# A change to a kernel

A Trainium2 kernel in raw Bass. Each change is traced through the code before it is run; then its result is given, and at the end why.

## The inputs

From the reference program:

~~~python
D_MODEL = 1024
BATCH = 1
SEQ = 1024
DEPTH = 2
CHUNK = 64
BRANCH_WIDTH = D_MODEL // 2
N_BRANCHES = 4
HEAD_DIM = 64
N_Q_HEADS = BRANCH_WIDTH // HEAD_DIM
N_KV_HEADS = 2
Q_PER_KV = N_Q_HEADS // N_KV_HEADS
KV_WIDTH = N_KV_HEADS * HEAD_DIM
WINDOW = 128
WINDOW_CHUNKS = WINDOW // CHUNK
ROPE_THETA = 10000.0
POOL_WINDOWS = (2, 4, 8, 16)
N_POOL_GROUPS = len(POOL_WINDOWS)
POOL_GROUP = BRANCH_WIDTH // N_POOL_GROUPS
SGU_CHUNK = 128
N_SGU_GROUPS = 4
SGU_GROUP = BRANCH_WIDTH // N_SGU_GROUPS
CONV_WIDTH = 31
EPS = 1e-6
_SIZES = (
    BRANCH_WIDTH, KV_WIDTH, KV_WIDTH, BRANCH_WIDTH,
    BRANCH_WIDTH, BRANCH_WIDTH,
    BRANCH_WIDTH, BRANCH_WIDTH, BRANCH_WIDTH,
    BRANCH_WIDTH, BRANCH_WIDTH, BRANCH_WIDTH,
    N_BRANCHES * D_MODEL,
)
IN_WIDTH = int(sum(_SIZES))
SPLIT_POINTS = tuple(int(v) for v in np.cumsum(_SIZES)[:-1])
kernel_name = "hybrid_parallel_gated_streaming_block"
_drawn_inputs = setup_inputs
def setup_inputs(seed: int = 0) -> dict:
    key = jax.random.key(seed)
    ks = jax.random.split(key, 20)
    f32 = jnp.float32
    nrm = lambda k, shape, s: jax.random.normal(k, shape, f32) * s
    L, W = DEPTH, BRANCH_WIDTH
    return {
        "x": nrm(ks[0], (BATCH, SEQ, D_MODEL), 1.0),
        "norm_g": 1.0 + nrm(ks[1], (L, D_MODEL), 0.05),
        "w_in": nrm(ks[2], (L, D_MODEL, IN_WIDTH), D_MODEL ** -0.5),
        "q_norm_g": 1.0 + nrm(ks[3], (L, HEAD_DIM), 0.05),
        "k_norm_g": 1.0 + nrm(ks[4], (L, HEAD_DIM), 0.05),
        "attn_sinks": nrm(ks[5], (L, N_Q_HEADS), 0.5),
        "pool_mix": nrm(ks[6], (L, N_POOL_GROUPS, POOL_GROUP, POOL_GROUP), POOL_GROUP ** -0.5),
        "pool_scale": 1.0 + nrm(ks[7], (L, W), 0.1),
        "sgu_ln_g": 1.0 + nrm(ks[8], (L, W), 0.05),
        "sgu_ln_b": nrm(ks[9], (L, W), 0.02),
        "sgu_w": nrm(ks[10], (L, N_SGU_GROUPS, SGU_CHUNK, SGU_CHUNK), SGU_CHUNK ** -0.5),
        "sgu_b": 1.0 + nrm(ks[11], (L, N_SGU_GROUPS, SGU_CHUNK), 0.1),
        "conv_w": nrm(ks[12], (L, CONV_WIDTH, W), CONV_WIDTH ** -0.5),
        "conv_b": nrm(ks[13], (L, W), 0.02),
        "conv_ln_g": 1.0 + nrm(ks[14], (L, W), 0.05),
        "conv_ln_b": nrm(ks[15], (L, W), 0.02),
        "w_branch": nrm(ks[16], (L, N_BRANCHES, W, D_MODEL), W ** -0.5),
        "w_out": nrm(ks[17], (L, D_MODEL, D_MODEL), D_MODEL ** -0.5),
    }
def setup_inputs(seed=0):
    import zlib
    import numpy as np
    out = dict(_drawn_inputs(seed))
    spreads = {}
    factors = {'q_norm_g': 8.0,
     'k_norm_g': 8.0,
     'attn_sinks': 8.0,
     'sgu_ln_g': 3.358,
     'sgu_ln_b': 7.84,
     'conv_b': 5.627,
     'conv_ln_g': 3.896,
     'conv_ln_b': 8.0}
    for name, (base, spread) in spreads.items():
        noise = np.random.default_rng([zlib.crc32(name.encode()), seed]).standard_normal(out[name].shape)
        drawn = base * np.exp(spread * noise) if base else spread * noise
        out[name] = __import__('jax').numpy.asarray(drawn.astype(out[name].dtype))
    for name, factor in factors.items():
        out[name] = (out[name] * factor).astype(out[name].dtype)
    return out
~~~

## The kernel

This version passes the check below. Parts that the changes do not touch are left out, as marked.

~~~python
from contextlib import ExitStack
import concourse.bass as bass
from concourse import mybir
from concourse.alu_op_type import AluOpType as ALU
F32 = mybir.dt.float32
F32R = mybir.dt.float32r
ACT = mybir.ActivationFunctionType
AX = mybir.AxisListType
P = 128
LAYERS = 2
D = 1024
SEQ = 1024
W = 512
HD = 64
CHUNK = 64
# ... lines 16 to 19 left out
HALF = 512
# ... lines 21 to 23 left out
POOL_W = (2, 4, 8, 16)
POOL_PAD = 16
PW = POOL_PAD + SEQ
EPS = 1e-6
SCALE = HD ** -0.5
NEG = -1e30
UK = 4
# ... lines 31 to 37 stand in the diff
C_CLG = C_CB + WT
C_CLB = C_CLG + WT
C_PS = C_CLB + WT
C_SG = C_PS + WT
C_SB = C_SG + WT
C_SINK = C_SB + WT
# ... lines 44 to 51 left out
STAGES = (("Q", 2), ("U", 2), ("ZC", 2), ("MC", 4), ("GLU", 4), ("ZA", 2), ("MA", 4), ("P", 2), ("ZB", 2), ("MB", 4),
          ("ZD", 2), ("MD", 4), ("O", 4))
MERGES = ("MC", "MA", "MB", "MD")
GATES = ("ZC", "ZA", "ZB", "ZD")
PROD = ("p1", "p6", "p5", "p7", "p2", "p3", "p4")
BLOCKS = ("B11", "B12", "B22", "B21")
BANK_OF = {"p1": "a", "p6": "b", "p5": "c", "p7": "d", "p2": "a", "p3": "c", "p4": "d",
           "B11": "b", "B12": "a", "B22": "c", "B21": "d"}
TAKEN_BEFORE = {"p1": 0, "p6": 0, "p5": 0, "p7": 0, "p2": 1, "p3": 1, "p4": 1,
                "B11": 1, "B12": 2, "B22": 2, "B21": 2}
TAKES = {"U": (2, 2, 2, 2), "GLU": (2, 1, 3, 3), "P": (2, 1, 2, 2), "Q": (2, 1, 2, 2), "O": (2, 2, 2, 2)}
TAKES.update({st: (3, 2, 3, 3) for st in MERGES}, **{st: (2, 2, 3, 3) for st in GATES})
SQUASHED = {"U": 0, "Q": 0, "P": 0, "GLU": 1, "O": 0}
SQUASHED.update({st: 3 for st in MERGES}, **{st: 4 for st in GATES})
FIRST_OUT = ("w11", "w21", "w12", "w22")
FIRST_BANK = {(0, 0): "b", (0, 1): "a", (1, 0): "d", (1, 1): "c"}
def blocks(st, i):
    return ("B11", "B21", "B12", "B22") if (st, i) == ("MD", 3) else BLOCKS
def schedule():
    unit, form, step, last, freed, bank, squashed, sums = {}, {}, {}, {}, {}, {}, {}, {}
# ... lines 72 to 79 left out
    for name, n in STAGES:
        merge = name in MERGES
        for i in range(n):
            bank[name, i], squashed[name, i], sums[name, i] = dict(count), n_sq, n_sum
            for q in ("w11", "w21", "w22", "w12") + (("bA", "bB") if merge else ()):
                unit[name, i, q] = len(unit)
            if (name, i) == ("O", 0):
# ... lines 87 to 94 left out
            for q in PROD + (("bA", "bB") if merge else ()):
                form[name, i, q] = len(form)
            for q in PROD + (blocks(name, i) if merge else ()):
                step[name, i, q] = len(step)
            for q in PROD:
                last[form[name, i, q]] = step[name, i, q]
            freed[unit[name, i, "w11"]] = form[name, i, "p5"]
            freed[unit[name, i, "w21"]] = form[name, i, "p7"]
            freed[unit[name, i, "w12"]] = form[name, i, "p2"]
            freed[unit[name, i, "w22"]] = form[name, i, "p4"]
# ... lines 105 to 113 left out
    return unit, form, step, last, freed, bank, count, squashed, n_sq, sums, n_sum
UNIT, FORM, STEP, LAST, FREED, BANK, BANK_N, SQ, SQ_N, SUM, SUM_N = schedule()
UNITS, FORMS, STEPS = len(UNIT), len(FORM), len(STEP)
CONV_GLU, CONV_ZA, CONV_MA, CONV_P, CONV_ZB = 10, 6, 16, 6, 2
def hybrid_block(nc, x, wstream, cols, rows, sgu_wt, pool_mix, rope, ident_in, edge_in, x_rows, out):
    ctx = ExitStack()
    with ctx:
        cursor = [(nc.sbuf_base + 31) // 32 * 32]
        def place(name, shape, dt, at=None):
# ... lines 123 to 130 left out
        def sem(name):
            return ctx.enter_context(nc.semaphore(name))
        fhi = [place(f"fhi{s}", [P, UK, HALF], F32R) for s in range(7)]
        flo = [place(f"flo{s}", [P, UK, HALF], F32R) for s in range(7)]
# ... lines 135 to 137 left out
        OPERAND = {"p1": S_B11, "p6": S_F6, "p5": S_F5, "p2": S_B21, "p7": S_F7, "p3": S_B22, "p4": S_F4}
# ... lines 139 to 211 left out
        st = place("st", [P, 8, 8], F32)
# ... lines 213 to 215 left out
        allp = place("allp", [P, LAYERS, C_N], F32)
# ... lines 217 to 223 left out
        acc = ctx.enter_context(nc.psum_tensor("acc", [P, 2, SEQ], F32))
        aux = ctx.enter_context(nc.psum_tensor("aux", [P, 2, SEQ], F32))
        BANK_AP = dict(a=acc[:, 0, 0:HALF], b=acc[:, 0, HALF:SEQ], c=acc[:, 1, 0:HALF], d=acc[:, 1, HALF:SEQ])
        qd = nc.dram_tensor("qd", (P, WT, SEQ), F32).ap()
        rd = nc.dram_tensor("rd", (LAYERS, TT, P), F32).ap()
# ... lines 229 to 244 left out
        q_loaded = [sem(f"q_loaded{i}") for i in range(2)]
        o_stored = [sem(f"o_stored{i}") for i in range(2)]
        o_loaded = sem("o_loaded")
        m_stored = [sem(f"m_stored{i}") for i in range(4)]
        m_added = [sem(f"m_added{i}") for i in range(4)]
        m_loaded = [sem(f"m_loaded{i}") for i in range(4)]
# ... lines 251 to 256 stand in the diff
        lo_made = sem("lo_made")
        step_done = sem("step_done")
        taken = {k: sem(f"taken_{k}") for k in "abcd"}
        squashed = sem("squashed")
        xsq_ready = sem("xsq_ready")
        xsq_added = sem("xsq_added")
# ... lines 263 to 331 left out
        X_DONE = [(0, 0), (0, 1), (1, 0), (1, 1)]
        for i in range(1, 4):
            X_DONE += [(2 * i + 1, 1), (2 * i, 0), (2 * i, 1), (2 * i + 1, 0)]
# ... lines 335 to 340 left out
        def begins_sum(n):
            return X_DONE[n] in ((0, 0), (0, 1))
# ... lines 343 to 346 left out
        FORM_SRC = {"B11": (x11, S_B11), "B22": (x22, S_B22), "B21": (x21, S_B21), "F5": (x11, S_F5),
# ... lines 348 to 363 left out
        def stepped(L, *key):
            return L * STEPS + STEP[key] + 1
        def split(L, *key):
            return L * FORMS + FORM[key] + 1
        def bank_n(L, bank, key, k=0):
            return L * BANK_N[bank] + BANK[key][bank] + k
# ... lines 370 to 384 left out
        def x_block(k, t):
            return XQ[k // UK, t][:, k % UK, :]
# ... lines 387 to 415 left out
        def _(sp):
            def load_unit(L, *key):
                u = L * UNITS + UNIT[key]
                if u >= RAWS:
                    before = u - RAWS
                    sp.wait_ge(lo_made, before // UNITS * FORMS + FREED[before % UNITS] + 1)
                sp.dma_start(raw[:, u % RAWS, :], wstream[u]).then_inc(raw_loaded[u % RAWS], 16)
# ... lines 423 to 426 left out
            def store_blocks(L, st, i):
                for n, q in enumerate(BLOCKS):
                    bank = BANK_OF[q]
                    sp.wait_ge(taken[bank], bank_n(L, bank, (st, i), {"B11": 2, "B12": 3, "B22": 3, "B21": 3}[q]))
                    r, t = PLACE[q]
                    sp.dma_start(md[2 * i + r, t], prev[:, n, :]).then_inc(m_stored[n], 16)
            def store_q(L, i):
                sp.wait_ge(roped, 3 * L + 2 + i)
# ... lines 435 to 439 left out
            def load_q(L, m):
                for p in range(2):
                    sp.wait_ge(q_stored[p], 16 * 8 * (L + 1))
                if m >= 2:
                    sp.wait_ge(scored, L * TT + m - 1)
# ... lines 445 to 447 left out
            def store_o(L, m):
                sp.wait_ge(o_ready, L * TT + m + 1)
                sp.dma_start(od[m], ost[:, m % 2, :, :].rearrange("p j c -> p (j c)")).then_inc(o_stored[m % 2], 16)
            def load_x(k):
                for t in (1, 0):
                    sp.dma_start(x_block(k, t), x[k * P:(k + 1) * P, t * HALF:(t + 1) * HALF]
                                 ).then_inc(x_first if (k, t) == (0, 1) else x_loaded[k], 16)
                    if (k, t) == (0, 1):
                        load_unit(0, "VS", 0)
                        sp.dma_start(allp[:], cols).then_inc(cols_loaded, 16)
                if k:
                    load_unit(0, "VS", k)
            def load_row(t):
                if t >= 4:
                    sp.wait_ge(rows_squared, t - 3)
# ... lines 463 to 468 left out
            load_rows(sp, 0)
            sp.wait_ge(norms_stored, 16)
            sp.dma_start(spreads[:], rd[0:1].rearrange("o t p -> o (t p)").partition_broadcast(P)
                         ).then_inc(spread_loaded, 16)
            for L in range(LAYERS):
# ... lines 474 to 478 left out
                if L == 0:
                    sp.dma_start(ident[:], ident_in).then_inc(ident_loaded, 16)
# ... lines 481 to 498 left out
                for i in range(4):
# ... lines 500 to 508 left out
                    if i == 3:
                        sp.wait_ge(step_done, stepped(L, "MC", 3, "B21"))
                        for p in range(2):
                            sp.wait_ge(o_stored[p], 16 * 4 * (L + 1))
                        for m in range(TT):
                            sp.dma_start(oc[:, :, m * P:(m + 1) * P], od[m].rearrange("p (j c) -> p j c", j=WT)
# ... lines 515 to 520 left out
                sp.wait_ge(pv_done, L * TT + TT)
                sp.dma_start(edge[:], edge_in).then_inc(edge_loaded, 16)
                for i in range(2):
                    if i == 0:
                        sp.wait_ge(taken["d"], bank_n(L, "d", ("MA", 2), 3))
                    else:
                        sp.wait_ge(taken["b"], bank_n(L, "b", ("MA", 3), 2))
                    sp.dma_start(pmix[i][:], pool_mix[L, 1 - i]).then_inc(mix_loaded[i], 16)
# ... lines 529 to 535 left out
                for i in range(4):
                    if i == 1:
                        sp.wait_ge(gated, first_gated(L, "ZD"))
                        for bank in "bcd":
                            sp.wait_ge(taken[bank], bank_n(L, bank, ("MD", 0)))
                        for n in range(4):
                            sp.wait_ge(m_added[n], 16 * adds_before(L, "MD"))
                        for d in range(6):
                            for t in range(2):
                                sp.dma_start(merged_block(d, t), md[d, t]).then_inc(mx_loaded[d], 16)
                        for n, q in enumerate(BLOCKS):
                            r, t = PLACE[q]
                            sp.dma_start(prev[:, n, :], md[6 + r, t]).then_inc(m_loaded[n], 16)
                    load_pair(L, "MD", i)
                load_pair(L, "O", 0)
                load_pair(L, "O", 1)
                sp.wait_ge(step_done, stepped(L, "MD", 3, "B22"))
                src = x if L == 0 else out
                if L:
                    for p in range(2):
                        sp.wait_ge(x_stored[p], 16 * KT * L)
                for i in range(4):
                    if i > 1:
                        load_pair(L, "O", i)
                    for k in ((0, 1), (2, 3), (4, 5), (6, 7))[i]:
# ... lines 561 to 566 stand in the diff
                u = L * UNITS + UNIT[key]
                if key[0] == "P":
                    pool.wait_ge(folded, folded_n(L, *key[1:]))
                else:
                    pool.wait_ge(raw_loaded[u % RAWS], 16 * (u // RAWS + 1))
                return raw[:, u % RAWS, :]
# ... lines 573 to 581 left out
            def add_block(L, st, i, q):
                n = BLOCKS.index(q)
                bank = BANK_OF[q]
                pool.wait_ge(taken[bank], bank_n(L, bank, (st, i), {"B11": 2, "B12": 3, "B22": 3, "B21": 3}[q]))
                if (st, i) == ("MA", 0):
                    pool.wait_ge(m_stored[n], 16 * 4 * (L + 1))
                elif i == 0:
# ... lines 589 to 595 left out
            for L in range(LAYERS):
# ... lines 597 to 601 left out
                for st, n in STAGES:
                    for i in range(n):
                        if (st, i) == ("O", 0):
# ... lines 605 to 623 left out
                        low(L, w21, st, i, "p7")
# ... lines 625 to 631 left out
                        low(L, w22, st, i, "p4")
# ... lines 633 to 637 left out
        def _(pe):
            def three(dst, hi, lo, slot, kt0, first, last, cols=slice(0, HALF), resumed=False, half=None):
                for k in range(UK):
                    if half and k == UK // 2:
                        half()
                    wh = whi[:, slot, k * P:(k + 1) * P]
                    wl = wlo[:, slot, k * P:(k + 1) * P]
                    for n, (w, m) in enumerate(((wh, hi), (wh, lo), (wl, hi))):
                        mm = nc.tensor.matmul(dst, w, m[:, kt0 + k, cols], start=first and k == 0 and n == 0,
                                              stop=last and k == UK - 1 and n == 2, skip_group_check=resumed)
                return mm
            def pair(L, st, i, between=None):
                between = between or {}
                for q in PROD + (blocks(st, i) if st in MERGES else ()):
                    if q in between:
                        between[q]()
                    bank = BANK_OF[q]
                    name = {"B11": "bA", "B12": "bA", "B22": "bB", "B21": "bB"}.get(q, q)
                    slot = (L * FORMS + FORM[st, i, name]) % SLOTS
                    half = None
                    if (st, i) == ("Q", 0):
                        if q == "p1":
                            pe.wait_ge(form_ready, form_n(L, RESTS, "B22", 1))
                        pe.wait_ge(form_ready, form_n(L, RESTS, NEEDS[q], 0))
                        def half(q=q):
                            pe.wait_ge(form_ready, form_n(L, RESTS, NEEDS[q], 1))
                        pe.wait_ge(vs_taken, 8 * L + (6 if bank in "ab" else 8))
                    if (st, i) == ("O", 1) and q in ("p6", "p5", "p7", "p4"):
# ... lines 666 to 672 stand in the diff
                    else:
                        t = PLACE[q][1]
                        if q == "B11":
                            pe.wait_ge(gated, first_gated(L, "Z" + st[1]))
                        mm = three(BANK_AP[bank], bhi, blo, slot, 0, True, True, slice(t * HALF, (t + 1) * HALF))
                    mm.then_inc(step_done, 1)
            def token_major(L):
                for k in range(KT):
# ... lines 681 to 685 left out
                    for n_tile, (kx, tile) in enumerate(work):
# ... lines 687 to 694 left out
                        slot = (L * FORMS + FORM["VS", kx]) % SLOTS
                        s = X_SLOT[kx // UK, tile // 4]
                        at = slice(tile % 4 * P, (tile % 4 + 1) * P)
                        for m, (h, w) in enumerate(((fhi, whi), (flo, whi), (fhi, wlo))):
                            mm = nc.tensor.matmul(tile_bank(tile), h[s][:, kx % UK, at], w[:, slot, :],
                                                  start=kx == 0 and m == 0, stop=kx == KT - 1 and m == 2)
                        if k == KT - 1 and n_tile == 3:
                            mm.then_inc(half_done, 1)
                        if tile == 3:
                            mm.then_inc(step_done, 1)
            def keys_values(L):
                for k in range(4):
                    pe.wait_ge(lo_made, split(L, "KV", k))
                    slot = (L * FORMS + FORM["KV", k]) % SLOTS
                    for tile in range(TT):
                        if k == 0 and tile % 4 == 0:
                            pe.wait_ge(vs_taken, 8 * L + 2 + tile // 2)
                        for e in range(2):
                            kx = 2 * k + e
                            s = X_SLOT[kx // UK, tile // 4]
                            at = slice(tile % 4 * P, (tile % 4 + 1) * P)
                            w_at = slice(e * 2 * P, (e + 1) * 2 * P)
                            for m, (h, w) in enumerate(((fhi, whi), (flo, whi), (fhi, wlo))):
                                mm = nc.tensor.matmul(kv_bank(tile), h[s][:, kx % UK, at], w[:, slot, w_at],
                                                      start=kx == 0 and m == 0 and tile % 2 == 0,
                                                      stop=kx == KT - 1 and m == 2, skip_group_check=True)
                    mm.then_inc(step_done, 1)
            def token_sums(L):
                pe.wait_ge(taken["d"], L * BANK_N["d"])
                pe.wait_ge(xsq_added, 2 * (KT - 1))
                for n in range(TT):
                    mm = nc.tensor.matmul(acc[:, 1, HALF + n:HALF + n + 1], sumsq[:, n * P:(n + 1) * P],
                                          ones[:, 0:1], start=True, stop=True)
                mm.then_inc(tok_summed, 1)
# ... lines 729 to 734 left out
            def turn_k(L):
                pe.wait_ge(ident_loaded, 16)
                pe.wait_ge(kv_taken, 16 * (L + 1))
                for t in range(TT):
                    mm = nc.tensor.transpose(aux[:, 0, t * P:(t + 1) * P], krow[:, t, :], ident[:])
                mm.then_inc(turned, 1)
            def sgu_mix(L, groups):
# ... lines 742 to 748 left out
                for g in groups:
                    for n in range(TT):
                        mm = nc.tensor.matmul(aux[:, g % 2, n * P:(n + 1) * P], vs[g // 2][:, g % 2, n, :],
                                              sgt[:, g, :], start=True, stop=True)
                    mm.then_inc(sgu_mixed, 1)
            def head_sums(L, n):
# ... lines 755 to 760 left out
                for t in range(2):
                    at = slice(t * HALF, (t + 1) * HALF)
                    nc.tensor.matmul(aux[:, n % 2, at], block_ones[:], sqh[n][:, at], start=True, stop=False)
                    mm = nc.tensor.matmul(aux[:, n % 2, at], block_ones[:], tmp_r[n][:, at], start=False, stop=True)
                mm.then_inc(qk_summed, 1)
            def scores(L, m):
# ... lines 767 to 773 left out
                for e in range(2):
                    for jp in range(2):
                        n = 2 * e + jp
                        for g in range(2):
                            rows_g = slice(g * HD, (g + 1) * HD)
                            keys = ks[rows_g, :] if e == 0 else kt[rows_g, m * P:(m + 1) * P]
                            mm = nc.tensor.matmul(aux[:, 0, g * HALF + n * P:g * HALF + (n + 1) * P],
                                                  qs[rows_g, m % 2, e, 2 * jp:2 * jp + 2, :],
                                                  keys, start=True, stop=True)
                mm.then_inc(scored, 1)
            def turn_probs(L, m):
# ... lines 785 to 787 left out
                for n in range(8):
                    mm = nc.tensor.transpose(aux[:, 1, n * P:(n + 1) * P], prob[:, n, :], ident[:])
                mm.then_inc(p_turned, 1)
            def weigh_values(L, m):
                pe.wait_ge(pt_ready, L * TT + m + 1)
                for e in range(2):
                    for g in range(2):
                        n = 4 * g + 2 * e
                        v = vst[:, m % 2, g * HD:(g + 1) * HD] if e == 0 else vt[:, m, g * HD:(g + 1) * HD]
                        mm = nc.tensor.matmul(aux[g * HD:(g + 1) * HD, 1, e * 4 * CHUNK:(e + 1) * 4 * CHUNK], v,
                                              probt[:, n:n + 2, :], start=True, stop=True)
                mm.then_inc(pv_done, 1)
            def fold(L, i, names):
                pe.wait_ge(mix_loaded[i], 16 * (L + 1))
                for q in names:
# ... lines 803 to 808 left out
                    for k in range(UK):
                        mm = nc.tensor.matmul(aux[:, 0, at + k * P:at + (k + 1) * P],
                                              raw[:, u % RAWS, k * P:(k + 1) * P],
                                              pmix[i][:, int(q in ("w21", "w22")), :], start=True, stop=True)
                    mm.then_inc(fold_done, 1)
            def conv_ones(done):
                for t in range(2):
                    at = slice(t * HALF, (t + 1) * HALF)
                    nc.tensor.matmul(aux[:, 0, at], ones_r[:], csum_hi[:, at], start=True, stop=False)
                    mm = nc.tensor.matmul(aux[:, 0, at], ones_r[:], csum_lo[:, at], start=False, stop=True)
                mm.then_inc(done, 1)
# ... lines 820 to 827 left out
            def first_out(L):
                for q in FIRST_OUT:
                    half, tile = {"w11": (0, 0), "w21": (0, 1), "w12": (1, 0), "w22": (1, 1)}[q]
                    pe.wait_ge(lo_made, split(L, "O", 0, q))
                    slot = (L * FORMS + FORM["O", 0, q]) % SLOTS
                    for t in range(2):
# ... lines 834 to 836 left out
                        bank = FIRST_BANK[tile, t]
                        if half == 0:
                            pe.wait_ge(taken[bank], bank_n(L, bank, ("O", 0)))
                        s = MIX_SLOT[operand[t]]
                        three(BANK_AP[bank], fhi[s], flo[s], slot, 0, half == 0, half == 1).then_inc(step_done, 1)
# ... lines 842 to 889 left out
        def _(act):
            def copy(dst, src):
                return nc.scalar.activation(dst, src, ACT.Copy)
            def high(f):
# ... lines 894 to 897 left out
                if f >= SLOTS:
                    old = f - SLOTS
                    act.wait_ge(step_done, old // FORMS * STEPS + LAST[old % FORMS] + 1)
                name = key[-1]
                if name in ("p6", "p5", "p7", "p3"):
                    act.wait_ge(sums_made, sum_n(L, key[0], key[1], {"p5": 1, "p6": 2, "p7": 3, "p3": 4}[name]))
# ... lines 904 to 965 left out
            def form_rounded(L, *parts):
                for q, n in parts:
                    src, slot = FORM_SRC[q]
                    if q in ("F5", "F6"):
                        act.wait_ge(step_done, stepped(L, "KV", 1))
                    elif q in ("F7", "B21"):
                        act.wait_ge(step_done, stepped(L, "KV", 2 + n))
                    else:
                        act.wait_ge(step_done, stepped(L, "VS", 3))
# ... lines 975 to 979 left out
                    copy(fhi[slot][:, at, :], src[:, at, :]).then_inc(form_hi, 1)
            def begin_pair(L, st, i, after=None):
                act.wait_ge(step_done, stepped(L, st, i, "p1"))
# ... lines 983 to 987 left out
            def squash(L, st, i, q, func):
                bank, k, buf = {"C22": ("d", 1, y1[:]), "C12": ("c", 2, v1[:]), "C21": ("d", 2, xs_of(st, i))}[q]
                if st not in MERGES:
                    buf = BANK_AP[{"C22": "b", "C12": "c", "C21": "d"}[q]]
                act.wait_ge(taken[bank], bank_n(L, bank, (st, i), k))
                nc.scalar.activation(buf, buf, func).then_inc(squashed, 1)
            def squash_first(L, st, i, func):
                act.wait_ge(step_done, stepped(L, st, i, "p2"))
                if st == "GLU" and i:
                    act.wait_ge(taken["d"], bank_n(L, "d", (st, i)))
# ... lines 998 to 1001 left out
            def branch_rounded(L, st, i, q, src):
                r, t = {"C11": (0, 0), "C22": (1, 1), "C12": (0, 1), "C21": (1, 0)}[q]
                if q == "C11":
                    act.wait_ge(taken["a"], bank_n(L, "a", (st, i), 2))
# ... lines 1006 to 1081 left out
            def take_kv(L, c):
                act.wait_ge(rms_turned, 16 * (L + 1))
                act.wait_ge(step_done, stepped(L, "KV", 3))
# ... lines 1085 to 1090 left out
            def square_a(L, n):
                if n:
                    st, i = QK_AT[n]
                    act.wait_ge(taken["a"], bank_n(L, "a", (st, i), 2))
                    act.wait_ge(taken["c"], bank_n(L, "c", (st, i), 2))
# ... lines 1096 to 1102 left out
            def square_b(L, n):
                st, i = QK_AT[n]
                act.wait_ge(taken["d"], bank_n(L, "d", (st, i), 2))
# ... lines 1106 to 1144 left out
            def mix_rounded(L, q, ds):
                if q == "F4":
                    act.wait_ge(step_done, stepped(L, "O", 0, "w21", 1))
                else:
                    act.wait_ge(step_done, stepped(L, "MD", 3, SLOT_LEFT[q]))
                for e in ds:
                    if q[0] == "F":
                        act.wait_ge(mix_formed, L * len(MIX_FORMS) + MIX_FORMS.index((q, e)) + 1)
                    else:
                        d, t = mix_src(q, e)
                        b = {(0, 0): "B11", (0, 1): "B12", (1, 1): "B22", (1, 0): "B21"}[d % 2, t]
                        bank = BANK_OF[b]
                        act.wait_ge(taken[bank], bank_n(L, bank, ("MD", d // 2), 2 if b == "B11" else 3))
                    copy(fhi[MIX_SLOT[q]][:, e, :], mix_part(q, e)).then_inc(mix_hi, 1)
# ... lines 1159 to 1179 left out
            for L in range(LAYERS):
# ... lines 1181 to 1201 left out
                act.wait_ge(step_done, stepped(L, "VS", 7))
# ... lines 1203 to 1218 left out
                def plain_pair(st, i, first=None, after=None):
                    begin_pair(L, st, i, after)
                    for q in ("p7", "p2", "p3", "p4"):
                        if q == "p2" and first:
                            act.wait_ge(step_done, stepped(L, st, i, "p2"))
# ... lines 1224 to 1235 left out
                plain_pair("Q", 1, first_of(qlo[1]), {
                    "p1": lambda: (square_a(L, 1), square_b(L, 1)),
                    "p6": lambda: (sgu_scales(), inverse_root(L, 0)),
                    "p7": lambda: (square_high(L, 1), swap_k(L)),
                    "p3": lambda: load_rope(L), "p4": lambda: normal_vsb(L)})
# ... lines 1241 to 1248 left out
                for i in range(4):
                    begin_pair(L, "GLU", i)
                    next_high(L, "GLU", i, "p7")
# ... lines 1252 to 1255 left out
                    next_high(L, "GLU", i, "p4")
# ... lines 1257 to 1262 left out
                for i in range(2):
                    def first(i=i):
                        copy(pt[tile_of("P", i, 0)][:, POOL_PAD:POOL_PAD + HALF], BANK_AP["a"]).then_inc(taken["a"], 1)
                    plain_pair("P", i, first, None if i else {
                        "p5": lambda L=L: take_folded(L, 1, ("w11", "w21")),
                        "p7": lambda L=L: take_folded(L, 1, ("w22", "w12"))})
# ... lines 1269 to 1305 left out
                merge_pair(L, "MD", 3, {"p1": lambda: mixes(("B11", range(4))),
                                        "p7": lambda: mixes(("F5", range(4))),
                                        "p2": lambda: mixes(("B21", (0, 1))),
                                        "p3": lambda: mixes(("B22", (0, 1))),
                                        "C21": lambda: mixes(("B12", range(4))),
                                        "bA": lambda: mixes(("B21", (2, 3)), ("B22", (2,)))})
# ... lines 1312 to 1317 stand in the diff
                def square_x(*ns):
                    if L + 1 < LAYERS:
                        for n in ns:
                            if n == 0:
                                act.wait_ge(mix_ready, mix_n(L, "F7", 3))
                            x_squared(n, x_block(*X_DONE[n]))
# ... lines 1324 to 1327 left out
                next_high(L, "O", 0, "w11")
                mixes(("F7", range(4)), ("F6", range(4)))
                next_high(L, "O", 0, "w21")
                store_x(0)
                next_high(L, "O", 0, "w12")
                store_x(1)
                store_x(2)
                next_high(L, "O", 0, "w22")
                store_x(3)
                def next_rounded(i, q, ks):
                    if L + 1 < LAYERS and i == 3:
                        act.wait_ge(step_done, stepped(L, "O", 3, q))
# ... lines 1340 to 1342 left out
                for i in range(1, 4):
                    begin_pair(L, "O", i, {"p1": lambda: square_x(0, 1), "p6": lambda: mixes(("F4", range(4))),
                                           "p5": lambda: square_x(2, 3)} if i == 1 else
                               {"p5": lambda i=i: next_rounded(i, "p5", (0, 1, 2, 3))})
                    next_high(L, "O", i, "p7")
                    new_x(4 * i)
                    next_high(L, "O", i, "p2")
                    new_x(4 * i + 1)
                    next_rounded(i, "p2", (4,))
                    next_high(L, "O", i, "p3")
                    new_x(4 * i + 2)
                    next_rounded(i, "p2", (5,))
                    next_high(L, "O", i, "p4")
                    new_x(4 * i + 3)
# ... lines 1357 to 1362 stand in the diff
                return nc.vector.tensor_tensor(out, a, b, ALU.mult)
            def add(out, a, b):
                return nc.vector.tensor_tensor(out, a, b, ALU.add)
            def sub(out, a, b):
                return nc.vector.tensor_tensor(out, a, b, ALU.subtract)
            def scaled(out, a, s, b, op):
                return nc.vector.scalar_tensor_tensor(out=out, in0=a, scalar=s, in1=b, op0=ALU.mult, op1=op)
            def square_added(n):
                half = X_DONE[n][1]
# ... lines 1372 to 1380 left out
            def x_rest(L, k, t):
                dve.wait_ge(x_hi, x_turn(L, k, t) + 1)
                s = X_SLOT[k // UK, t]
                scaled(flo[s][:, k % UK, :], x_block(k, t), allp[:, L, C_G + k:C_G + k + 1],
                       fhi[s][:, k % UK, :].bitcast(F32), ALU.subtract).then_inc(x_ready, 1)
            def h_scale(L, k, t):
# ... lines 1387 to 1390 left out
                scaled(x_block(k, t), x_block(k, t), allp[:, L, C_G + k:C_G + k + 1], norm, ALU.mult
                       ).then_inc(h_scaled, 1)
            def rest_b22(L):
                for n in range(2):
                    at = slice(2 * n, 2 * n + 2)
                    dve.wait_ge(b22_copied, 2 * L + n + 1)
                    sub(flo[S_B22][:, at, :].rearrange("p k t -> p (k t)"), x22[:, at, :].rearrange("p k t -> p (k t)"),
                        acc[:, 1 - n, :]).then_inc(form_ready, 1)
            def form(L, q):
                for n in range(2):
                    at = slice(2 * n, 2 * n + 2)
                    b11, b12, b22, b21 = (b[:, at, :] for b in (x11, x12, x22, x21))
                    dve.drain()
                    if q == "F5":
                        op = sub(b11, b11, b12)
                    elif q == "F7":
                        op = sub(b12, b22, b12)
                    elif q == "F6":
# ... lines 1409 to 1412 left out
            def form_rest(L, *parts):
                for q, n in parts:
                    src, slot = FORM_SRC[q]
                    at = slice(2 * n, 2 * n + 2)
                    dve.wait_ge(form_hi, form_n(L, HIGHS, q, n))
                    sub(flo[slot][:, at, :], src[:, at, :], fhi[slot][:, at, :].bitcast(F32)).then_inc(form_ready, 1)
# ... lines 1419 to 1421 left out
            def square_low(L, n):
                dve.wait_ge(qk_high, 3 * L + n + 1)
                sub(tmp_r[n][:], tmp[n][:], sqh[n][:].bitcast(F32)).then_inc(qk_low, 1)
# ... lines 1425 to 1435 left out
            def rotate_q(L, i):
                a_, b_, root, sine = qlo[i], qhi[i], aux[:, 1 - i, :], aux[:, i, 0:HALF]
                a_sine, b_sine = aux[:, i, HALF:SEQ], tmp[1 + i][:, 0:HALF]
                def table(t):
                    at = slice(t * HALF, (t + 1) * HALF)
# ... lines 1441 to 1445 left out
                def turn(t):
                    at = slice(t * HALF, (t + 1) * HALF)
# ... lines 1448 to 1453 left out
                def join(t):
                    at = slice(t * HALF, (t + 1) * HALF)
# ... lines 1456 to 1467 left out
            def sum_x(L, st, i):
                x_ = xs_of(st, i)
                dve.wait_ge(taken["a"], bank_n(L, "a", (st, i), 1))
                dve.wait_ge(step_done, stepped(L, st, i, "p6"))
                add(x_, x_, BANK_AP["b"]).then_inc(taken["b"], 1)
            def sum_v(L, st, i):
                dve.wait_ge(step_done, stepped(L, st, i, "p5"))
                dve.drain()
                add(v1[:], xs_of(st, i), BANK_AP["c"]).then_inc(taken["c"], 1)
            def sum_22(L, st, i, dst):
                dve.wait_ge(step_done, stepped(L, st, i, "p7"))
                dve.drain()
                scaled(dst, v1[:], -1.0, BANK_AP["d"], ALU.subtract).then_inc(taken["d"], 1)
            def sum_12(L, st, i, dst):
                dve.wait_ge(step_done, stepped(L, st, i, "p3"))
                dve.drain()
                return add(dst, v1[:], BANK_AP["c"])
            def sum_21(L, st, i, dst):
                dve.wait_ge(step_done, stepped(L, st, i, "p4"))
# ... lines 1487 to 1512 left out
            def gate_rest(L, st, i, q, src):
# ... lines 1514 to 1519 left out
                if q == "C11":
                    sub(blo[:, j, at], src(j)[:, at], bhi[:, j, at].bitcast(F32)).then_inc(gated, 1)
                else:
                    bank = {"C22": "b", "C12": "c", "C21": "d"}[q]
                    sub(blo[:, j, at], BANK_AP[bank], bhi[:, j, at].bitcast(F32)).then_inc(taken[bank], 1)
# ... lines 1525 to 1558 left out
            def merge_block(L, st, i, q):
                n = BLOCKS.index(q)
                bank = BANK_OF[q]
# ... lines 1562 to 1569 left out
                if q == "B11":
                    dve.wait_ge(taken["a"], bank_n(L, "a", (st, i), 2))
                else:
                    dve.wait_ge(squashed, squash_n(L, st, i, {"B22": 1, "B12": 2, "B21": 3}[q]))
                dve.wait_ge(step_done, stepped(L, st, i, q))
                if st != "MD":
                    mul(dst, gate_buf, BANK_AP[bank]).then_inc(taken[bank], 1)
                else:
# ... lines 1578 to 1585 left out
                    add(merged_block(d, t), merged_block(d, t), BANK_AP[bank]).then_inc(taken[bank], 1)
# ... lines 1587 to 1601 left out
            def row_max(L, m):
# ... lines 1603 to 1613 left out
                sub(st[:, SDIFF, :], st[:, NMAX, :], nsink[:]).then_inc(rowmax, 1)
# ... lines 1615 to 1663 left out
            for L in range(LAYERS):
# ... lines 1665 to 1739 left out
                for i in range(2):
# ... lines 1741 to 1762 left out
                    dve.wait_ge(step_done, stepped(L, "U", i, "p2"))
# ... lines 1764 to 1803 left out
                for i in range(4):
# ... lines 1805 to 1822 left out
                    dve.wait_ge(taken["a"], bank_n(L, "a", ("GLU", i), 2))
# ... lines 1824 to 1836 left out
                dve.wait_ge(step_done, stepped(L, "MA", 3, "B21"))
# ... lines 1838 to 1854 left out
                dve.wait_ge(taken["a"], bank_n(L, "a", ("P", 0), 2))
# ... lines 1856 to 1870 left out
                dve.wait_ge(taken["a"], bank_n(L, "a", ("P", 1), 2))
# ... lines 1872 to 1886 left out
                def sum_low(n):
                    dve.wait_ge(csum_high, 2 * L + n + 1)
                    sub(csum_lo[:], cv[WT], csum_hi[:].bitcast(F32)).then_inc(csum_low, 1)
# ... lines 1890 to 1906 left out
                def invert(e):
                    dve.wait_ge(d_root, L + 1)
                    at = slice(e * 256, (e + 1) * 256)
# ... lines 1910 to 1919 left out
                def mix_rest(q, ds):
                    for e in ds:
# ... lines 1922 to 1924 left out
                        sub(flo[s][:, e, :], mix_part(q, e), fhi[s][:, e, :].bitcast(F32)
                            ).then_inc(mix_ready, 1)
                def mix_form(q, ds):
                    for e in ds:
                        dve.drain()
                        dst = mix_part(q, e)
                        if q == "F5":
                            op = sub(dst, merged_block(e, 0), merged_block(e, 1))
                        elif q == "F7":
                            op = sub(dst, merged_block(e + 4, 1), dst)
                        elif q == "F6":
# ... lines 1936 to 1953 left out
                def squares_behind(n):
                    if L + 1 < LAYERS and n >= 0:
                        square_added(n)
                def first_x(n):
                    d, t = X_DONE[n]
                    bank = FIRST_BANK[d, t]
                    dve.wait_ge(xin_loaded[d], 32 * (L + 1))
                    dve.wait_ge(step_done, stepped(L, "O", 0, ("w12", "w22")[d], t))
                    add(x_block(d, t), x_block(d, t), BANK_AP[bank]).then_inc(taken[bank], 1)
# ... lines 1963 to 1971 left out
                sum_x(L, "O", 1)
                sum_v(L, "O", 1)
                mix_rest("F4", all4)
                def next_rest(i, *ks):
                    if L + 1 < LAYERS and i == 3:
# ... lines 1977 to 1979 left out
                for i in range(1, 4):
                    if i == 1:
                        sum_22(L, "O", 1, BANK_AP["b"])
                        for n in range(3):
                            squares_behind(n)
                    else:
                        for e in range(2):
                            dve.wait_ge(xin_loaded[2 * i + e], 32 * (L + 1))
                        sum_x(L, "O", i)
                        squares_behind(4 * i - 2)
# ... lines 1990 to 1995 stand in the diff
                    add(x_block(2 * i + 1, 1), x_block(2 * i + 1, 1), BANK_AP["b"]).then_inc(taken["b"], 1)
                    if i == 1:
                        squares_behind(3)
                    next_rest(i, 1)
                    dve.wait_ge(step_done, stepped(L, "O", i, "p2"))
                    add(x_block(2 * i, 0), x_block(2 * i, 0), BANK_AP["a"]).then_inc(taken["a"], 1)
                    squares_behind(4 * i)
                    next_rest(i, 2)
                    sum_12(L, "O", i, BANK_AP["c"])
                    dve.drain()
                    add(x_block(2 * i, 1), x_block(2 * i, 1), BANK_AP["c"]).then_inc(taken["c"], 1)
# ... lines 2007 to 2015 stand in the diff
                    next_rest(3, 4, 5, 6, 7)
                    for t in range(2):
                        dve.wait_ge(x_stored[t], 16 * KT * (L + 1))
def column_tiles():
    names = ["q", "k", "v", "za", "p", "zb", "u", "vs", "zc", "ga", "gb", "zd"]
    sizes = [W, P, P, W, W, W, W, W, W, W, W, W]
    at = dict(zip(names, [sum(sizes[:i]) for i in range(len(sizes))]))
    return at, sum(sizes)
def kernel(**inputs):
# ... lines 2025 to 2028 left out
    at, merge0 = column_tiles()
# ... lines 2030 to 2041 left out
    for l in range(LAYERS):
# ... lines 2043 to 2079 left out
    assert wstream.shape[0] == LAYERS * UNITS
# ... lines 2081 to 2083 left out
    for l in range(LAYERS):
# ... lines 2085 to 2098 left out
    rows = np.ascontiguousarray(a["sgu_b"].reshape(LAYERS, W))
    sgu_wt = np.ascontiguousarray(a["sgu_w"].transpose(0, 3, 1, 2))
    pool_mix = np.ascontiguousarray(a["pool_mix"].reshape(LAYERS, 2, 2, P, P).transpose(0, 1, 3, 2, 4))
# ... lines 2102 to 2106 left out
        np.tile(t.astype(np.float32).T, (4, 1)) for t in (np.cos(ang), np.sin(ang))]))
# ... lines 2108 to 2120 left out
~~~

## The check

Each version is built for the chip and then run in the instruction-level simulator with its race detector on. The run must end, and the outputs must be finite and agree with the reference within bounds. A version can fail by a data race, a semaphore race, a deadlock, NaN or inf, wrong values, a read of memory that it has not written, or a refusal by the build. The simulator fills memory that was never written with NaN and refuses most reads of bytes that still belong to an earlier tile.

## Change 1, to the kernel above

~~~diff
--- before.py
+++ after.py
@@ -31,7 +31,7 @@
 UW = UK * P
 RAWS = 6
 SLOTS = 4
-WARMUP = 18
+WARMUP = 15
 C_G = 0
 C_CW = C_G + KT
 C_CB = C_CW + WT * TAPS
@@ -251,6 +251,9 @@
         mx_loaded = [sem(f"mx_loaded{i}") for i in range(6)]
         xin_loaded = [sem(f"xin_loaded{i}") for i in range(KT)]
         x_stored = [sem(f"x_stored{t}") for t in range(2)]
+        end_done = sem("end_done")
+        end_added = sem("end_added")
+        end_stored = sem("end_stored")
         consts_made = sem("consts_made")
         sums_made = sem("sums_made")
         hi_made = sem("hi_made")
@@ -561,6 +564,10 @@
                         for p in range(2):
                             sp.dma_start(x_block(k, p), src[k * P:(k + 1) * P, p * HALF:(p + 1) * HALF]
                                          ).then_inc(xin_loaded[k], 16)
+            sp.wait_ge(end_added, 1)
+            d, t = X_DONE[15]
+            sp.dma_start(out[d * P:(d + 1) * P, t * HALF:t * HALF + HALF // 2], x_block(d, t)[:, 0:HALF // 2]
+                         ).then_inc(end_stored, 16)
         @block.gpsimd
         def _(pool):
             def loaded(L, *key):
@@ -666,7 +673,16 @@
                         pe.wait_ge(mix_ready, mix_n(L, {"p6": "F6", "p5": "F5", "p7": "F7", "p4": "F4"}[q], 3))
                     pe.wait_ge(lo_made, split(L, st, i, name))
                     pe.wait_ge(taken[bank], bank_n(L, bank, (st, i), TAKEN_BEFORE[q]))
-                    if q in PROD:
+                    if (L, st, i, q) == (LAYERS - 1, "O", 3, "p4"):
+                        s = OPERAND[q]
+                        pe.wait_ge(taken["b"], bank_n(L, "b", (st, i), 2))
+                        for e in range(2):
+                            at = slice(e * HALF // 2, (e + 1) * HALF // 2)
+                            mm = three(BANK_AP["db"[e]][:, at], fhi[s], flo[s], slot, 0, e == 1, True, at,
+                                       resumed=e == 0)
+                            if e == 0:
+                                mm.then_inc(end_done, 1)
+                    elif q in PROD:
                         s = OPERAND[q]
                         mm = three(BANK_AP[bank], fhi[s], flo[s], slot, 0, q not in ("p2", "p4"), True,
                                    resumed=q in ("p2", "p4"), half=half)
@@ -1312,6 +1328,11 @@
                 def store_x(n):
                     d, t = X_DONE[n]
                     bank = X_BANK[d, t]
+                    if (L, n) == (LAYERS - 1, 15):
+                        act.wait_ge(taken[bank], bank_n(L, bank, ("O", d // 2), 2))
+                        act.dma_start(out[d * P:(d + 1) * P, t * HALF + HALF // 2:(t + 1) * HALF],
+                                      x_block(d, t)[:, HALF // 2:HALF]).then_inc(x_stored[t], 16)
+                        return
                     act.wait_ge(taken[bank], bank_n(L, bank, ("O", d // 2), 1 if d < 2 else 2))
                     act.dma_start(out[d * P:(d + 1) * P, t * HALF:(t + 1) * HALF], x_block(d, t)
                                   ).then_inc(x_stored[t], 16)
@@ -1357,6 +1378,7 @@
                 next_rounded(3, "p2", (6, 7))
             for t in range(2):
                 act.wait_ge(x_stored[t], 16 * LAYERS * KT)
+            act.wait_ge(end_stored, 16)
         @block.vector
         def _(dve):
             def mul(out, a, b):
@@ -1990,6 +2012,10 @@
                         sum_v(L, "O", i)
                         squares_behind(4 * i - 1)
                     next_rest(i, 0)
+                    if (L, i) == (LAYERS - 1, 3):
+                        at = slice(HALF // 2, HALF)
+                        dve.wait_ge(step_done, stepped(L, "O", 3, "p7"))
+                        sub(x_block(7, 0)[:, at], x_block(7, 0)[:, at], BANK_AP["d"][:, at])
                     if i > 1:
                         sum_22(L, "O", i, BANK_AP["b"])
                     dve.drain()
@@ -2007,9 +2033,17 @@
                     sub(x_block(2 * i + 1, 0), x_block(2 * i + 1, 0), xs_of("O", i))
                     squares_behind(4 * i + 1)
                     next_rest(i, 3)
+                    left = slice(0, HALF)
+                    if (L, i) == (LAYERS - 1, 3):
+                        left, at = slice(HALF // 2, HALF), slice(0, HALF // 2)
+                        dve.wait_ge(end_done, 1)
+                        dve.drain()
+                        sub(x_block(7, 0)[:, at], x_block(7, 0)[:, at], BANK_AP["d"][:, at]).then_inc(end_added, 1)
                     dve.wait_ge(step_done, stepped(L, "O", i, "p4"))
                     dve.drain()
-                    sub(x_block(2 * i + 1, 0), x_block(2 * i + 1, 0), BANK_AP["d"]).then_inc(taken["d"], 1)
+                    from_bank = BANK_AP["d" if left.start == 0 else "b"]
+                    sub(x_block(2 * i + 1, 0)[:, left], x_block(2 * i + 1, 0)[:, left], from_bank[:, left]
+                        ).then_inc(taken["d"], 1)
                 if L + 1 < LAYERS:
                     squares_behind(14)
                     squares_behind(15)
~~~

### Trace

1. The diff, hunk by hunk.
 - `WARMUP` goes from 18 to 15.
 - New semaphores `end_done`, `end_added`, `end_stored`.
 - SP, after its layer loop: wait `end_added` ≥ 1, then store columns 0:256 of `x_block(d, t)` for `X_DONE[15]`, adding 16 to `end_stored`.
 - PE: the last layer's ("O", 3, "p4") becomes two column halves, into banks d and b.
 - ACT: `store_x(15)` of the last layer stores columns 256:512 only; a final wait on `end_stored`.
 - DVE, before `sum_22` of the last pair: `x_block(7, 0)` right half minus bank d right half.
 - DVE, at the end of that pair: left half minus d, then right half minus b.

2. Indices. `X_DONE` starts with 4 entries, and each i in 1..3 adds 4. The last four, for i=3, are (7,1), (6,0), (6,1), (7,0), at indices 12 to 15. So n=15 is (d, t) = (7, 0), the block DVE updates. SP stores out rows 896:1024, columns 0:256. ACT stores `t * HALF + HALF // 2` = 256 to 512. Together they cover the former 0:512 once, without overlap.

3. Arithmetic. Formerly bank d held p7, p4 accumulated onto it, and DVE computed x − xs − (p7+p4). Left half now: e=0 calls `three` with first=False on `BANK_AP["d"][:, 0:256]`, so d = p7+p4, and x − xs − d follows. Right half: the early `sub` takes x − p7, the whole-block `sub` removes xs, and the last `sub` removes bank b, which holds p4 alone. The sum is the same; only rounding order differs.

4. Accumulation bits. p7 opened d with start=True, k=0, n=0, over all 512 columns. Does anything clear them before e=0? The Trainium skill's PSUM page says only TensorE changes the bits and `first_mm` clears its own bank. p2 is in a, p3 in c, so d's bits stand. For e=1, first=True puts start on k=0, n=0 in bank b. That clears all of b's bits, and columns 256:512 are overwritten, then accumulated by the remaining 11 matmuls. Whatever DVE left in b does not enter. Bank b's left half is not read again: `from_bank[:, left]` has left = 256:512.

5. Arguments of `three`: dst, hi, lo, slot 0..3, kt0=0, first, last=True, cols=at. dst is 256 wide, and the moving slice `m[:, k, cols]` is 256 wide. `e * HALF // 2` gives 0 and 256; the ends are 256 and 512. The `resumed` flag is True for e=0, as p4 had before. Output is within one bank in both cases.

6. Is bank b free when e=1 starts? Its uses in the pair: PE p6; DVE `sum_x` reads it, `taken["b"]` +1; `sum_22` writes `BANK_AP["b"]`; the `add` into `x_block(7, 1)` reads it and increments again. That is two takes, matching `TAKES["O"]` = (2, 2, 2, 2). PE waits `bank_n(L, "b", (st, i), 2)`, base plus 2, so the add has completed. No later printed line of the pair touches b until the final `sub`. That `sub` waits for `step_done` of p4.

7. Bank d. The early DVE `sub` reads d[256:512] after `step_done` p7. Could PE write d under it? PE's p4 waits `taken["d"]` at base+1, which `sum_22` increments, and `sum_22` is later on DVE with `dve.drain()` between. So the early read is finished. PE in the meantime writes a and c.
 After e=0 ends, `end_done` is attached to its last matmul, and the skill says matmuls complete in program order. DVE then reads d[0:256] while PE writes b. These are different banks, so no collision arises.

8. Could the wait on `taken["b"]` close a cycle? The add needs `sum_22`, which needs p7, and p7 precedes p4 on PE. The new DVE wait for p7 stands just ahead of `sum_22`, which waits for the same value. `next_rest` does nothing in the last layer. `end_done` is needed by DVE only after the add, `sum_12` and the xs `sub`; PE's p4 needs d at 1 and b at 2, both earlier on DVE. No cycle.

9. DVE read-after-write on `x_block(7, 0)`. The block is filled by SP DMA, and for i=3 DVE waits `xin_loaded[6]` and `[7]` ahead of `sum_x`, so the early `sub` reads loaded data. Early `sub` to xs `sub`: drains in `sum_22`, before both adds and in `sum_12` lie between. xs `sub` to left `sub`: `dve.drain()` after the `end_done` wait. xs `sub` to right `sub`: the same drain and another. The skill warns that queue order alone is unsafe on DVE; explicit drains stand at each link.

10. Stores. `end_added` is incremented by the left `sub` itself, so SP reads finished bytes 0:256, while DVE's remaining write is to 256:512. ACT waits `taken["d"]` at base+2: `sum_22` is 1, the final `sub` is 2, and the left `sub` increments `end_added` rather than `taken["d"]`. ACT reads the right half only. Does the SP write to `out` race with layer 1's loads from `out`? DVE waited for `xin_loaded[7]` before `end_added`, and layer 0's stores were waited for by SP through `x_stored`.

11. Counts. `step_done` is still incremented once for p4, by the outer `mm.then_inc` on e=1's last matmul. `x_stored[0]` still gets 16 × 8 per layer, 256 in all, since ACT's half store adds 16 once. `end_stored` has one DMA and its wait is 16. `end_done` and `end_added` have one incrementer and fire once, because each is guarded by the last layer or lies after SP's loop. No different increments can satisfy these waits.

12. Legality. Each new DVE op has one SBUF input, one PSUM input and an SBUF output, fp32. `BANK_AP` and `x_block` are two-dimensional, so `[:, at]` cuts columns. `left` is defined for every i, and with `slice(0, HALF)` the source is bank d as before. In SP, the new lines use `X_DONE` and `x_block`, defined before the blocks. Three semaphores are added; the total cannot be formed, as many declarations are left out.

13. `WARMUP`: its use is in left-out lines. The name suggests a count of matmuls that warm the clock; nothing printed derives an index or a semaphore value from it.

14. Weighing. The riskiest access is p4's right half overwriting bank b. It is closed by `pe.wait_ge(taken["b"], bank_n(L, "b", (st, i), 2))`. The next is the early read of d, closed by `sum_22` carrying `taken["d"]` after a drain. The unseen remainder is `WARMUP`'s use, `new_x` and the semaphore total. The forecast is that the version passes.

Verdict before the run: it passes the check (chance of passing: 91 in 100).

### Result

The version passed the check. It also gave the right result on a Trainium2 chip.

## Why change 1 passed

A near version failed with a data race:

~~~text
PsumBankConflict: PSUM bank conflict (core 0): DVE READ(acc) and the earlier PE WRITE(acc) both use PSUM bank 3, partitions 0-31, and nothing orders them: the earlier instruction is PE instruction #9255 and engine DVE is only synchronized with PE instructions through #9243.
Prior Instruction I-14473 :  PE Matmult out=[dt.float32@acc_set+1792:[[2048, 128], [1, 256]]] in=[dt.float32r@fhi3_52_set+1792:[[2048, 128], [1, 256]], dt.float32r@wlo_76_set+896:[[2048, 128], [1, 128]]] start_tensor_calc=False stop_tensor_calc=True tile_size=(128, 128) tile_position=(0, 0)  update:S[step_done]++1
[cut]
~~~

From that version to this one:

~~~diff
--- before.py
+++ after.py
@@ -676,7 +676,9 @@
                     if (L, st, i, q) == (LAYERS - 1, "O", 3, "p4"):
                         s = OPERAND[q]
+                        pe.wait_ge(taken["b"], bank_n(L, "b", (st, i), 2))
                         for e in range(2):
                             at = slice(e * HALF // 2, (e + 1) * HALF // 2)
-                            mm = three(BANK_AP[bank][:, at], fhi[s], flo[s], slot, 0, False, True, at, resumed=True)
+                            mm = three(BANK_AP["db"[e]][:, at], fhi[s], flo[s], slot, 0, e == 1, True, at,
+                                       resumed=e == 0)
                             if e == 0:
                                 mm.then_inc(end_done, 1)
@@ -2011,4 +2013,8 @@
                         squares_behind(4 * i - 1)
                     next_rest(i, 0)
+                    if (L, i) == (LAYERS - 1, 3):
+                        at = slice(HALF // 2, HALF)
+                        dve.wait_ge(step_done, stepped(L, "O", 3, "p7"))
+                        sub(x_block(7, 0)[:, at], x_block(7, 0)[:, at], BANK_AP["d"][:, at])
                     if i > 1:
                         sum_22(L, "O", i, BANK_AP["b"])
@@ -2036,5 +2042,6 @@
                     dve.wait_ge(step_done, stepped(L, "O", i, "p4"))
                     dve.drain()
-                    sub(x_block(2 * i + 1, 0)[:, left], x_block(2 * i + 1, 0)[:, left], BANK_AP["d"][:, left]
+                    from_bank = BANK_AP["d" if left.start == 0 else "b"]
+                    sub(x_block(2 * i + 1, 0)[:, left], x_block(2 * i + 1, 0)[:, left], from_bank[:, left]
                         ).then_inc(taken["d"], 1)
                 if L + 1 < LAYERS:
~~~

The likeliest break is DVE's left-half `sub`, released by `end_done` while PE is still working on the second half of p4. The PSUM page's rule is that a bank × quadrant must be guarded whatever the columns. Here `BANK_AP["db"[e]]` sends e=1 to bank b, so DVE reads d[0:256] while PE writes b[256:512].

The near version wrote both halves to `BANK_AP[bank]`. Its message names a PE write at acc+1792 = 1024+512+256, which is bank 3 (d), columns 256:512. It carries `step_done`, so it is the last e=1 matmul. The DVE read is the left-half `sub`, which waits for `end_done` and so is synchronized only through #9243. #9255 − #9243 = 12, which is the 4×3 matmuls of one `three` call.

Moving the half requires the other changed lines. `pe.wait_ge(taken["b"], bank_n(L, "b", (st, i), 2))` holds PE until DVE's `add` has read b. `first` = `e == 1` makes the first matmul overwrite b. The early `sub` takes p7's right half from d before `sum_22` raises `taken["d"]`, and the last `sub` takes p4's right half from b. Without the b wait, PE could write b beside the `add` read (not run); the `sum_22` write is already finished, because p4 also waits for `taken["d"]`, which `sum_22` raises.

The trace in hindsight. The forecast was right. Step 7 decided it with "These are different banks", supported by step 6's count of two takes on b, and the near version's message confirms that separation matters.

One slip, in step 9: "before both adds". Three adds lie between the early and the xs `sub`, into blocks (7,1), (6,0) and (6,1). Drains are printed before the first and third only. The ordering stands, since `sum_22` alone drains after the early `sub`.

Step 13 rested on left-out lines and a guess from the name `WARMUP`; step 12 left the semaphore total open. The pass settles that the build accepts both, and the chip run gave the right result.

To carry over. When a matmul group is split by columns so that DVE can read one part early, check that the part still being written lies in another PSUM bank. Then check that the new bank's last reader is waited for and that the first matmul there overwrites.
